# A change to a kernel

A Trainium2 kernel in Tile for eight cores. Each change is traced through the code before it is run; then its result is given, and at the end why.

## The inputs

From the reference program:

~~~python
D_MODEL = 1024
BATCH = 1
SEQ = 2048
DEPTH = 1
CTX_LEN = 256
GRID_W = 64
MIX_WIDTH = D_MODEL
CONV_WIDTH = MIX_WIDTH // 2
RG_WIDTH = MIX_WIDTH - CONV_WIDTH
CONV_K = 31
CONV_PAD = (CONV_K - 1) // 2
RG_CONV_K = 4
RG_PAD_L = RG_CONV_K // 2
RG_PAD_R = RG_CONV_K - 1 - RG_PAD_L
RG_HEADS = 8
RG_HEAD_DIM = RG_WIDTH // RG_HEADS
RG_C = 8.0
FFN_DIM = ((11 * D_MODEL // 4 + 127) // 128) * 128
FFN_CONV_K = 3
N_MOD = 6
LN_EPS = 1e-5
DEEPNORM_ALPHA = (2.0 * DEPTH) ** 0.25
DEEPNORM_BETA = (8.0 * DEPTH) ** -0.25
COL_CONV_GATE = CONV_WIDTH
COL_RG_X = 2 * CONV_WIDTH
COL_RG_GATE = 2 * CONV_WIDTH + RG_WIDTH
IN_COLS = 2 * CONV_WIDTH + 2 * RG_WIDTH
kernel_name = "hybrid_conformer_rglru_dit_trunk"
~~~

The reference program's inputs, by name, type and shape, before any split over the cores:

~~~text
x: bfloat16 [1, 2048, 1024]
c: bfloat16 [1, 1024]
ctx: bfloat16 [1, 256, 1024]
c_ctx: bfloat16 [1024]
w_ada: bfloat16 [1, 1024, 6144]
b_ada: bfloat16 [1, 6144]
w_in: bfloat16 [1, 1024, 2048]
conv_w: bfloat16 [1, 31, 512]
conv_b: bfloat16 [1, 512]
conv_ln_g: bfloat16 [1, 512]
conv_ln_b: bfloat16 [1, 512]
rg_conv_w: bfloat16 [1, 4, 512]
rg_conv_b: bfloat16 [1, 512]
rg_wa: bfloat16 [1, 2, 8, 64, 64]
rg_ba: bfloat16 [1, 2, 512]
rg_wx: bfloat16 [1, 2, 8, 64, 64]
rg_bx: bfloat16 [1, 2, 512]
rg_lambda: bfloat16 [1, 2, 512]
w_out: bfloat16 [1, 1024, 1024]
ln1_g: bfloat16 [1, 1024]
ln1_b: bfloat16 [1, 1024]
ffn_up: bfloat16 [1, 1024, 5632]
ffn_dw: bfloat16 [1, 3, 3, 5632]
ffn_dw_b: bfloat16 [1, 5632]
ffn_down: bfloat16 [1, 2816, 1024]
ln2_g: bfloat16 [1, 1024]
ln2_b: bfloat16 [1, 1024]
~~~

## The kernel

This version passes the check below. Parts that the changes do not touch are left out, as marked.

~~~python
from concourse import bass, mybir
from concourse.masks import make_identity
BF = mybir.dt.bfloat16
F32 = mybir.dt.float32
A = mybir.ActivationFunctionType
O = mybir.AluOpType
E = mybir.EngineType
G = [list(range(8))]
ALPHA = 2.0 ** 0.25
EPS = 1e-5
DBG = None
def input_shard_spec():
    s8 = ("core_a", "core_b", "hbm")
    return {
# ... lines 15 to 22 left out
        "rg_wx": (None, None, s8, None, None),
        "rg_bx": (None, None, s8),
        "rg_lambda": (None, None, s8),
        "ffn_down": (None, s8, None),
# ... lines 27 to 33 stand in the diff
        if DBG is None:
            return
        d = nc.dram_tensor(name, list(ap.shape), ap.dtype)
        nc.sync.dma_start(out=d[tuple(slice(None) for _ in ap.shape)], in_=ap)
        DBG.append(name)
    def xchg(dst, items):
        with tc.collective(replica_groups=G, shared_outs=[dst], sems=1) as cc:
            (r,) = cc.sems
            tot = 0
            for o, i, form, pat, sizes in items:
                tot += cc.remote_dma_broadcast_einops(o, i, remote_sem=r, sizes=sizes, **{form: pat})
            cc.wait_inc(r, tot, acquire=[dst])
    def a2a(dst, o, i):
        xchg(dst, [(o, i, "rearrange", "R p S c -> S p R c", None)])
    def gather(dst, o, i):
        xchg(dst, [(o, i, "repeat", "R p f -> S p R f", None)])
    pid = nc.sync.partition_id()
# ... lines 51 to 60 stand in the diff
        nc.vector.memset(eps[:], EPS)
        ones_bd = cp.tile([128, 128], BF, name="ones_bd")
# ... lines 63 to 69 left out
        WU = cp.tile([128, 8, 704], BF, name="WU")
        DW = cp.tile([128, 6, 9, 32], BF, name="DW")
        DWB = cp.tile([128, 22], F32, name="DWB")
        P3c = cp.tile([128, 32], F32, name="P3c")
# ... lines 74 to 80 stand in the diff
        def warm(func):
            nc.scalar.activation(junk[:], eps[:], func)
        with tc.sbuf_pool(name="mix", bufs=1) as mp:
# ... lines 84 to 86 left out
            wada_src = ins["w_ada"][0].rearrange("(p j) n -> p j n", j=8)
# ... lines 88 to 93 left out
            x_sb = mp.tile([128, 2, 1024], BF, name="x_sb", tag="x_sb")
            for h in range(2):
                nc.scalar.dma_start(
                    out=x_sb[64 * h : 64 * h + 64, :, :],
                    in_=ins["x"][0, 128 * h : 128 * h + 128, :].rearrange("(q t) d -> t q d", q=2),
                )
            ctx_sb = mp.tile([32, 1024], BF, name="ctx_sb")
# ... lines 101 to 108 stand in the diff
            nc.gpsimd.dma_start(out=P1d[36:37], in_=ins["rg_conv_b"][:].unsqueeze(1).to_broadcast([1, 2, 64]))
            nc.gpsimd.dma_start(out=P1d[37:38], in_=ins["rg_ba"][:])
            nc.gpsimd.dma_start(out=P1d[38:39], in_=ins["rg_bx"][:])
# ... lines 112 to 156 stand in the diff
                    for c0, n, d0 in ((0, 256, 256 * g), (256, 64, 512 + 64 * g), (320, 32, 640 + 32 * g)):
                        nc.sync.dma_start(out=WU[:, :, d0 : d0 + n], in_=up_src[:, :, g, bass.ds(pid * 352 + c0, n)])
            cc16 = mp.tile([128, 2, 8], BF, name="cc16")
            nc.scalar.activation(cc16[:], cin[:], A.Silu)
# ... lines 161 to 180 stand in the diff
                        a1p[:, 2 * m : 2 * m + 2],
# ... lines 182 to 187 left out
            for m in range(2):
# ... lines 189 to 196 stand in the diff
            CW = mp.tile([128, 2, 64], BF, name="CW")
            for p in range(2):
                for o in range(2):
                    sl = slice(64 * o, 64 * o + 64)
                    c = 31 + 2 * p + o
                    nc.vector.tensor_scalar(CW[sl, p, :], id64[sl, :], P1c[sl, c : c + 1], None, O.mult)
            sp = mp.tile([128, 4], F32, name="sp")
            nc.scalar.activation(sp[:, 0:1], P1c[:, 39:40], A.Softplus, scale=-1.0)
            nc.vector.tensor_scalar(sp[:, 1:2], sp[:, 0:1], -4.0, None, O.mult)
# ... lines 206 to 212 stand in the diff
                o, i = hT[:, k, :, 0:128], xT[:, k]
                if k % 3 == 2:
                    nc.scalar.activation(o, i, A.Identity, scale=A1f[:, 8 + k, 0:1], bias=A1f[:, k, 0:1])
# ... lines 216 to 227 left out
            nc.vector.scalar_tensor_tensor(
# ... lines 229 to 231 left out
                P1c[:, 0:31].unsqueeze(2).to_broadcast([128, 31, 64]),
                O.mult,
# ... lines 234 to 241 stand in the diff
                    for k in range(8):
                        for h in range(2):
                            mm(
                                pv[64 * h : 64 * h + 64, s, :],
                                lhsT=win[2][:, k, w0 : w0 + 64],
                                rhs=hT[:, k, h, :],
                                start=k == 0,
# ... lines 249 to 261 stand in the diff
                tot = 0
                for o in range(2):
                    for t, n, c0, cn in ((XC, 256, 128, 16), (XL, 2048, 0, 128)):
# ... lines 265 to 271 left out
                cc.wait_inc(r, tot, acquire=[XL[:], XC[:]])
# ... lines 273 to 280 stand in the diff
                        for h in range(2):
                            mm(
                                ps[64 * h : 64 * h + 64, s, :],
                                lhsT=win[w][:, k, w0 : w0 + 64],
                                rhs=hT[:, k, h, 0:128],
                                start=k == 0,
                                stop=k == 7,
# ... lines 288 to 302 stand in the diff
                        for q in range(2):
                            mm(
                                pg[64 * q : 64 * q + 64, s, :],
# ... lines 306 to 317 left out
            chunks = [(0, 256)] + [(256 + 512 * c, 512) for c in range(4)]
# ... lines 319 to 325 stand in the diff
                    b = src[:, e - n : e][:, ::-1]
                    mm(pc[0:64, 0:n], lhsT=CW[:, p, :], rhs=f, start=p == 0, stop=p == 1)
                    mm(pc[64:128, 0:n], lhsT=CW[:, p, :], rhs=b, start=p == 0, stop=p == 1)
                sl = slice(c0, c0 + n)
                nc.vector.tensor_scalar(xr[:, sl], pc[:, 0:n], P1c[:, 36:37], None, O.add)
# ... lines 331 to 338 stand in the diff
                nc.scalar.activation(av[:, sl], ta[:, sl], A.Exp, scale=sp[:, 1:2], bias=sp[:, 1:2])
                a2 = mp.tile([128, 512], F32, name="a2", bufs=2)
                nc.gpsimd.tensor_tensor(a2[:, 0:n], av[:, sl], av[:, sl], O.mult)
                ti = mp.tile([128, 512], BF, name="ti", bufs=2)
                nc.scalar.activation(ti[:, 0:n], px[:, 0:n], A.Tanh, scale=0.5, bias=hb2[:, 1:2])
                nc.scalar.activation(ta[:, sl], ta[:, sl], A.Tanh, scale=sp[:, 2:3], bias=sp[:, 2:3])
                nc.vector.scalar_tensor_tensor(u1[:, sl], ti[:, 0:n], 1.0, xr[:, sl], O.add, O.mult)
                nc.vector.scalar_tensor_tensor(ta[:, sl], a2[:, 0:n], 1.0, ta[:, sl], O.add, O.mult)
            def rg_scan(c):
                c0, n = chunks[c]
                sl = slice(c0, c0 + n)
                sq = mp.tile([128, 512], BF, name="sq", bufs=2)
                nc.scalar.activation(sq[:, 0:n], ta[:, sl], A.Sqrt, scale=0.25)
# ... lines 352 to 364 stand in the diff
                            mm(
                                cps[h][64 * q : 64 * q + 64, :],
                                lhsT=CD[64 * h : 64 * h + 64, k, :],
                                rhs=U[64 * h : 64 * h + 64, :, 64 * q + k : 64 * q + k + 64],
                                start=k == 0,
# ... lines 370 to 398 stand in the diff
            yv = mp.tile([128, 8, 2, 64], BF, name="yv")
            for h in range(2):
                nc.scalar.activation(
                    yv[:, :, h, :], cps[h][:].rearrange("p (s t) -> p s t", s=8), A.Identity, bias=P1c[:, 35:36]
                )
            YC = mp.tile([128, 8, 128], BF, name="YC")
# ... lines 405 to 416 stand in the diff
                        a2p[:, m : m + 1],
                        lhsT=wadaB[:, j, 128 * m : 128 * m + 128],
# ... lines 419 to 423 left out
            nc.gpsimd.tensor_copy(P2x[:, 0, :].rearrange("p (g c) -> p g c", g=2), P2[:, :, 256:320])
            for o in range(2):
# ... lines 426 to 432 stand in the diff
            nc.tensor.transpose(pd[:, 64:86], PB[:].rearrange("p j c -> p (j c)"), ident[0:22, 0:22])
            ysq = mp.tile([128, 8, 128], BF, name="ysq")
            hsum = mp.tile([128, 8, 128], BF, name="hsum")
# ... lines 436 to 442 stand in the diff
                    mm(ph[64 * q : 64 * q + 64, :], lhsT=ident[:, 64:128], rhs=bw[:, b, :, q, :], start=False, stop=True)
                nc.scalar.copy(hsum[:, 4 * b : 4 * b + 4, :], ph[:].rearrange("p (s c) -> p s c", s=4))
# ... lines 445 to 449 left out
            nc.vector.tensor_tensor(a2c[:], a2p[:, 0:4], P3b[:], O.add)
            gather(A2[:], A2[:], a2c[:])
            DWc = mp.tile([128, 6, 10], F32, name="DWc")
# ... lines 453 to 462 stand in the diff
            nc.scalar.activation(m2[:], st[:, 0:128], A.Square)
            var = mp.tile([128, 128], F32, name="var")
            nc.vector.scalar_tensor_tensor(var[:], m2[:], -1.0, st2[:, 0:128], O.mult, O.add)
# ... lines 466 to 468 left out
            rsb = mp.tile([128, 128], BF, name="rsb")
            nc.vector.tensor_copy(rsb[:], rs[:])
            nm = mp.tile([128, 128], BF, name="nm")
# ... lines 472 to 483 left out
            for half in range(2):
                sl = slice(4 * half, 4 * half + 4)
# ... lines 486 to 489 left out
            warm(A.Sqrt)
            hg = cp.tile([128, 8], F32, name="hg")
            hb = cp.tile([128, 8], F32, name="hb")
# ... lines 493 to 500 stand in the diff
                    id32[:].unsqueeze(1).to_broadcast([128, 9, 32]),
                    DWc[:, b, 0:9].unsqueeze(2).to_broadcast([128, 9, 32]),
# ... lines 503 to 510 stand in the diff
                    d0 = 128 * (4 * kh + k)
                    for r in range(8):
                        for q in range(2):
                            mm(
# ... lines 515 to 519 left out
                                skip_group_check=True,
                            )
# ... lines 522 to 528 stand in the diff
                        t1p[q][dh][:],
                        lhsT=ident[:],
                        rhs=ax[:, q, 512 * dh : 512 * dh + 512],
                        start=True,
                        stop=False,
                        skip_group_check=True,
                    )
            for kh in range(2):
                w_out(1, kh)
                for k in range(4):
                    kk = 4 * kh + k
                    sl = slice(128 * k, 128 * k + 128)
                    nc.vector.tensor_scalar(mixT[:, 0, kk, :], mps[0][kh][:, sl], A2f[:, kk : kk + 1], None, O.mult)
                    nc.scalar.activation(mixT[:, 1, kk, :], mps[1][kh][:, sl], A.Copy, scale=A2f[:, kk : kk + 1])
            for q in range(2):
                for kk in range(8):
                    mm(
# ... lines 546 to 550 left out
                        skip_group_check=True,
                    )
# ... lines 553 to 559 stand in the diff
                nc.vector.bn_aggr(mv[:, q, :], bst[:, q])
                nc.scalar.activation(sd[:, q, 0:1], mv[:, q, 1:2], A.Sqrt, bias=eps[:])
            def inv(q):
# ... lines 563 to 574 stand in the diff
                        nc.vector.tensor_scalar(o, i, hg[:, k : k + 1], hb[:, k : k + 1], O.mult, O.add)
# ... lines 576 to 584 left out
            for dh in range(2):
                nc.vector.tensor_scalar(
# ... lines 587 to 603 stand in the diff
                nc.gpsimd.memset(t[:, 0, :], 0.0)
                nc.gpsimd.memset(t[:, 33, :], 0.0)
# ... lines 606 to 611 stand in the diff
            def evac(o, i):
# ... lines 613 to 615 left out
                else:
# ... lines 617 to 623 stand in the diff
                            lhsT=WU[:, k, 128 * b : 128 * b + 128],
                            rhs=H2[i][:, :, k, :],
                            start=k == 0,
# ... lines 627 to 633 stand in the diff
                            ps[64 * rg : 64 * rg + 64, 0:256],
                            lhsT=WU[:, k, 640:704],
                            rhs=H2[i][:, 4 * rg : 4 * rg + 4, k, :],
# ... lines 637 to 640 left out
                if n == 0:
                    nc.vector.memset(WD[:, 0, 0:2], 0.0)
                    for j in range(4):
                        nc.sync.dma_start(
                            out=WD[32 * j : 32 * j + 32], in_=ins["ffn_down"][0].rearrange("(g p) d -> p g d", p=32)
# ... lines 646 to 653 stand in the diff
                        for j in range(4):
                            if b < 5:
                                r0 = 8 * j + dy
                                src = z[b]
                            else:
                                if j // 2 != i // 2:
                                    continue
                                r0 = 8 * (j % 2) + dy
                                src = zs
                            mm(
                                ps[i][32 * j : 32 * j + 32, :],
                                lhsT=DW[32 * i : 32 * i + 32, b, tap, :],
                                rhs=src[32 * i : 32 * i + 32, r0 : r0 + 8, dx : dx + 64],
                                start=tap == 0,
                                stop=tap == 8,
                            )
                return ps
# ... lines 671 to 674 left out
            def gmul(pu, g, ge, sl):
                nc.vector.scalar_tensor_tensor(act[sl, g, :], pu[sl], DWB[sl, g : g + 1], ge[sl], O.add, O.mult)
# ... lines 677 to 692 stand in the diff
                gmul(p5[2 * rg], 10, ge, sl)
# ... lines 694 to 788 stand in the diff
~~~

## The check

Each version is built for the chip and then run in the instruction-level simulator with its race detector on. The run must end, and the outputs must be finite and agree with the reference within bounds. A version can fail by a data race, a semaphore race, a deadlock, NaN or inf, wrong values, a read of memory that it has not written, or a refusal by the build. The simulator fills memory that was never written with NaN and refuses most reads of bytes that still belong to an earlier tile. Tile gives a tile its slot at its first write; tiles of one tag take their slots in the order in which the code first writes them, while other ready work may be reordered; a deadlock over slots is found when the kernel is built. The race detector takes semaphore waits and drains, with what follows from them, as order. Queue order serves between TensorE's matmuls and transposes, except in the row-tile case below; on another engine it does not order a compute instruction's write after an earlier compute instruction's read, whatever the distance. It also counts as data races, when nothing orders them, two engines on one PSUM bank and 32-partition quadrant, reads included; two matmuls from different row tiles of one tiling mode into one bank and quadrant; and two Pool instructions in which different Q7 cores both read or both write the same 16 partitions, the cores being counted from each operand's start partition. A wait on an engine's compute instruction covers its earlier compute instructions. Most reads of SBUF or PSUM bytes last written under another tensor's name are refused, padding included.

## Change 1, to the kernel above

~~~diff
--- before.py
+++ after.py
@@ -27,7 +27,7 @@
     }
 def kernel(tc, ins, outs):
     nc = tc.nc
-    with tc.manual_schedule(engines={E.PE, E.Activation, E.DVE}):
+    with tc.manual_schedule(engines={E.PE, E.Activation, E.DVE, E.Pool}):
         body(tc, nc, ins, outs[0])
 def body(tc, nc, ins, out):
     def dbg(name, ap):
@@ -51,10 +51,12 @@
     mm = nc.tensor.matmul
     with (
         tc.sbuf_pool(name="const", bufs=1) as cp,
-        tc.psum_pool(name="psum", bufs=8) as pp,
+        tc.psum_pool(name="psum", bufs=1) as pp,
     ):
-        def bank(nm, dt=F32, shape=None):
-            return pp.tile(shape or [128, 512], dt, name=nm, tag="ps")
+        def bank(i, dt=F32, shape=None):
+            return pp.tile(shape or [128, 512], dt, name=f"pb{i}", tag=f"pb{i}")
+        def hold(ap):
+            nc.vector.memset(ap, 0.0)
         ident = cp.tile([128, 128], BF, name="ident")
         make_identity(nc, ident[:])
         eps = cp.tile([128, 1], F32, name="eps")
@@ -74,7 +76,7 @@
         A2 = cp.tile([128, 8, 4], F32, name="A2")
         A2f = A2[:].rearrange("p r b -> p (r b)")
         LT = cp.tile([128, 4, 1024], BF, name="LT")
-        h2s = cp.tile([128, 4, 8, 64], BF, name="h2s")
+        h2s = cp.tile([128, 2, 8, 128], BF, name="h2s")
         xr1 = cp.tile([128, 2, 1024], BF, name="xr1")
         G2t = cp.tile([128, 8, 128], BF, name="G2t")
         junk = cp.tile([128, 1], F32, name="junk")
@@ -101,8 +103,16 @@
             nc.scalar.dma_start(out=ctx_sb[:], in_=ins["ctx"][0])
             win = [mp.tile([128, 8, 512], BF, name=f"win{i}", tag=f"win{i}") for i in range(4)]
             win_src = ins["w_in"][0].rearrange("(k p) n -> p k n", p=128)
-            for i in (2, 1, 0, 3):
-                nc.sync.dma_start(out=win[i][:], in_=win_src[:, :, 512 * i : 512 * i + 512])
+            def load_win(i):
+                for n in range(2):
+                    c0 = 256 * n
+                    nc.sync.dma_start(
+                        out=win[i][:, :, c0 : c0 + 256], in_=win_src[:, :, 512 * i + c0 : 512 * i + c0 + 256]
+                    )
+            load_win(2)
+            WAc = mp.tile([128, 2, 64], BF, name="WAc")
+            for g, nm in enumerate(["rg_wa", "rg_wx"]):
+                nc.sync.dma_start(out=WAc[:, g, :], in_=ins[nm][0, :, 0].rearrange("d i j -> (d i) j"))
             P1 = mp.tile([40, 128], BF, name="P1")
             P1d = P1[:].rearrange("r (q c) -> r q c", q=2)
             nc.gpsimd.dma_start(out=P1d[31:35], in_=ins["rg_conv_w"][0].unsqueeze(1).to_broadcast([4, 2, 64]))
@@ -112,45 +122,61 @@
             nc.gpsimd.dma_start(out=P1d[39:40], in_=ins["rg_lambda"][:])
             nc.gpsimd.dma_start(out=P1d[35:36], in_=ins["conv_b"][:].unsqueeze(1).to_broadcast([1, 2, 64]))
             nc.gpsimd.dma_start(out=P1d[0:31], in_=ins["conv_w"][0].unsqueeze(1).to_broadcast([31, 2, 64]))
+            XL = mp.tile([128, 2056], BF, name="XL")
+            XC = mp.tile([128, 264], BF, name="XC")
+            nc.gpsimd.memset(XL[:, 0:2], 0.0)
+            nc.gpsimd.memset(XL[:, 2048:2056], 0.0)
+            nc.gpsimd.memset(XC[:, 0:2], 0.0)
+            nc.gpsimd.memset(XC[:, 256:264], 0.0)
+            U = mp.tile([128, 8, 158], BF, name="U")
+            nc.gpsimd.memset(U[0:64, 0, 0:15], 0.0)
+            nc.gpsimd.memset(U[64:128, 7, 143:158], 0.0)
             WA = mp.tile([128, 2, 128], BF, name="WA")
             nc.vector.memset(WA[:], 0.0)
-            for g, nm in enumerate(["rg_wa", "rg_wx"]):
-                for d in range(2):
-                    nc.scalar.dma_start(out=WA[64 * d : 64 * d + 64, g, 64 * d : 64 * d + 64], in_=ins[nm][0, d, 0])
             wadaB = mp.tile([128, 8, 512], BF, name="wadaB")
-            nc.sync.dma_start(out=wadaB[:], in_=wada_src[:, :, bass.ds(2048 + pid * 512, 512)])
             P3 = mp.tile([36, 128], BF, name="P3")
-            nc.sync.dma_start(
-                out=P3[32:36, :], in_=ins["b_ada"][:, bass.ds(2048 + pid * 512, 512)].rearrange("o (m n) -> (o m) n", m=4)
-            )
-            for i, nm in enumerate(["ln1_g", "ln1_b"]):
-                nc.sync.dma_start(out=P3[8 * i : 8 * i + 8, :], in_=ins[nm][0, :].rearrange("(k p) -> k p", p=128))
-            for i, nm in enumerate(["conv_ln_g", "conv_ln_b"]):
+            P2 = mp.tile([9, 2, 352], BF, name="P2")
+            PB = mp.tile([22, 4, 32], BF, name="PB")
+            def load_params():
+                for n in range(2):
+                    c0 = 256 * n
+                    nc.sync.dma_start(
+                        out=wadaB[:, :, c0 : c0 + 256], in_=wada_src[:, :, bass.ds(2048 + c0 + pid * 512, 256)]
+                    )
                 nc.sync.dma_start(
-                    out=P3[16 + 8 * i : 24 + 8 * i, :].rearrange("r (q c) -> r q c", q=2),
-                    in_=ins[nm][0, :].rearrange("(r c) -> r c", c=64).unsqueeze(1).to_broadcast([8, 2, 64]),
-                )
-            P2 = mp.tile([9, 2, 352], BF, name="P2")
-            nc.sync.dma_start(
-                out=P2[:],
-                in_=ins["ffn_dw"][0].rearrange("a b (g c) -> (a b) g c", g=2)[:, :, bass.ds(pid * 352, 352)],
-            )
-            PB = mp.tile([22, 4, 32], BF, name="PB")
-            for g in range(2):
+                    out=P3[32:36, :],
+                    in_=ins["b_ada"][:, bass.ds(2048 + pid * 512, 512)].rearrange("o (m n) -> (o m) n", m=4),
+                )
+                for i, nm in enumerate(["ln1_g", "ln1_b"]):
+                    nc.sync.dma_start(out=P3[8 * i : 8 * i + 8, :], in_=ins[nm][0, :].rearrange("(k p) -> k p", p=128))
+                for i, nm in enumerate(["conv_ln_g", "conv_ln_b"]):
+                    nc.sync.dma_start(
+                        out=P3[16 + 8 * i : 24 + 8 * i, :].rearrange("r (q c) -> r q c", q=2),
+                        in_=ins[nm][0, :].rearrange("(r c) -> r c", c=64).unsqueeze(1).to_broadcast([8, 2, 64]),
+                    )
                 nc.sync.dma_start(
-                    out=PB[11 * g : 11 * g + 11],
-                    in_=ins["ffn_dw_b"][0, bass.ds(2816 * g + pid * 352, 352)]
-                    .rearrange("(i c) -> i c", c=32)
-                    .unsqueeze(1)
-                    .to_broadcast([11, 4, 32]),
-                )
-            WO = [mp.tile([128, 4, 1024], BF, name=f"WO{i}", tag=f"win{(2, 1, 0, 3)[i]}") for i in range(4)]
+                    out=P2[:],
+                    in_=ins["ffn_dw"][0].rearrange("a b (g c) -> (a b) g c", g=2)[:, :, bass.ds(pid * 352, 352)],
+                )
+                for g in range(2):
+                    nc.sync.dma_start(
+                        out=PB[11 * g : 11 * g + 11],
+                        in_=ins["ffn_dw_b"][0, bass.ds(2816 * g + pid * 352, 352)]
+                        .rearrange("(i c) -> i c", c=32)
+                        .unsqueeze(1)
+                        .to_broadcast([11, 4, 32]),
+                    )
             wo_src = ins["w_out"][0].rearrange("(r p) d -> p r d", p=64)
-            def load_wo(i):
+            WO = {}
+            def load_wo(i, t):
+                WO[i] = mp.tile([128, 4, 1024], BF, name=f"WO{i}", tag=t)
+                hold(WO[i][:, 0, 0:2])
                 for q in range(2):
                     nc.sync.dma_start(out=WO[i][64 * q : 64 * q + 64], in_=wo_src[:, 4 * i : 4 * i + 4, :])
             up_src = ins["ffn_up"][0].rearrange("(k p) (g n) -> p k g n", p=128, g=2)
             def load_late():
+                hold(WU[:, 0, 0:2])
+                hold(LT[:, 0, 0:2])
                 for i, nm in enumerate(["ln1_g", "ln1_b", "ln2_g", "ln2_b"]):
                     nc.sync.dma_start(out=LT[:, i, :], in_=ins[nm][:, :].to_broadcast([128, 1024]))
                 for g in range(2):
@@ -161,20 +187,20 @@
             xT = mp.tile([128, 8, 2, 128], BF, name="xT")
             ctxT = mp.tile([128, 8, 32], BF, name="ctxT")
             for q in range(2):
-                tp = bank("tp", BF, [128, 8, 128])
+                tp = bank(q, BF, [128, 8, 128])
                 for k in range(8):
                     nc.tensor.transpose(tp[:, k, :], x_sb[:, q, 128 * k : 128 * k + 128], ident[:])
                 for h in range(2):
                     nc.vector.tensor_copy(xT[:, :, h, 64 * q : 64 * q + 64], tp[:, :, 64 * h : 64 * h + 64])
-            tpc = bank("tpc", BF, [128, 8, 128])
+            tpc = bank(2, BF, [128, 8, 128])
             for k in range(8):
                 nc.tensor.transpose(tpc[:, k, 0:32], ctx_sb[:, 128 * k : 128 * k + 128], ident[0:32, 0:32])
             nc.vector.tensor_copy(ctxT[:], tpc[:, :, 0:32])
-            ptb = bank("ptb", BF, [128, 1024])
+            ptb = bank(3, BF, [128, 1024])
             nc.tensor.transpose(ptb[:, 0:2], PbA[:], ident[0:2, 0:2])
             bA = mp.tile([128, 2], F32, name="bA")
             nc.vector.tensor_copy(bA[:], ptb[:, 0:2])
-            a1p = bank("a1p")
+            a1p = bank(4)
             for m in range(2):
                 for j in range(8):
                     mm(
@@ -189,8 +215,11 @@
                 nc.vector.tensor_scalar(a1[:, 2 * m : 2 * m + 2], a1p[:, 2 * m : 2 * m + 2], bA[:, m : m + 1], None, O.add)
             A1 = mp.tile([128, 8, 4], F32, name="A1")
             gather(A1[:], A1[:], a1[:])
+            for i in (1, 0):
+                hold(win[i][:, 0, 0:512:256])
+                load_win(i)
             A1f = A1[:].rearrange("p r (b c) -> p (r b) c", b=2)
-            pt1 = bank("pt1", BF, [128, 1024])
+            pt1 = bank(5, BF, [128, 1024])
             nc.tensor.transpose(pt1[:, 0:40], P1[:], ident[0:40, 0:40])
             P1c = mp.tile([128, 40], F32, name="P1c")
             nc.vector.tensor_copy(P1c[:], pt1[:, 0:40])
@@ -206,7 +235,12 @@
             nc.vector.tensor_scalar(sp[:, 2:3], sp[:, 0:1], 4.0, None, O.mult)
             hb2 = mp.tile([128, 2], F32, name="hb2")
             nc.vector.tensor_scalar(hb2[:], P1c[:, 37:39], 0.5, None, O.mult)
+            for d in range(2):
+                sl = slice(64 * d, 64 * d + 64)
+                nc.vector.tensor_copy(WA[sl, :, sl], WAc[sl])
             warm(A.Tanh)
+            ax = mp.tile([128, 2, 1024], BF, name="ax")
+            nc.vector.tensor_scalar(ax[:], x_sb[:], ALPHA, None, O.mult)
             hT = mp.tile([128, 8, 2, 144], BF, name="hT")
             nc.vector.tensor_scalar(A1f[:, 8:16, :], A1f[:, 8:16, :], 1.0, None, O.add)
             for k in range(8):
@@ -234,8 +268,8 @@
                 O.mult,
             )
             rx = mp.tile([128, 8, 144], BF, name="rx")
-            for s0, n in ((0, 3), (3, 3), (6, 2)):
-                ps = bank("rxp")
+            for g, (s0, n) in enumerate(((0, 3), (3, 3), (6, 2))):
+                ps = bank(g)
                 pv = ps[:, 0:432].rearrange("p (s c) -> p s c", s=3)
                 for s in range(n):
                     w0 = 64 * (s0 + s)
@@ -249,13 +283,6 @@
                                 stop=k == 7,
                             )
                 nc.scalar.copy(rx[:, s0 : s0 + n, :], pv[:, 0:n, :])
-            load_wo(0)
-            XL = mp.tile([128, 2056], BF, name="XL")
-            XC = mp.tile([128, 264], BF, name="XC")
-            nc.gpsimd.memset(XL[:, 0:2], 0.0)
-            nc.gpsimd.memset(XL[:, 2048:2056], 0.0)
-            nc.gpsimd.memset(XC[:, 0:2], 0.0)
-            nc.gpsimd.memset(XC[:, 256:264], 0.0)
             pat = "R (h p) S c -> S p R h c"
             with tc.collective(replica_groups=G, shared_outs=[XL[:], XC[:]], sems=1) as cc:
                 (r,) = cc.sems
@@ -273,8 +300,8 @@
             us = mp.tile([128, 8, 128], BF, name="us")
             tg = mp.tile([128, 8, 128], BF, name="tg")
             pcg = {}
-            def proj_h(w, half, nm):
-                ps = bank(nm).rearrange("p (s c) -> p s c", s=4)
+            def proj_h(w, half, b):
+                ps = bank(b).rearrange("p (s c) -> p s c", s=4)
                 for s in range(4):
                     w0 = 64 * (4 * half + s)
                     for k in range(8):
@@ -288,15 +315,15 @@
                             )
                 return ps
             def cg(half):
-                pcg[half] = proj_h(1, half, "pg")
+                pcg[half] = proj_h(1, half, 3)
                 nc.scalar.activation(tg[:, 4 * half : 4 * half + 4, :], pcg[half], A.Tanh, scale=0.5)
             def cv(half):
-                ps = proj_h(0, half, "pv")
+                ps = proj_h(0, half, 4)
                 sl = slice(4 * half, 4 * half + 4)
                 nc.vector.scalar_tensor_tensor(us[:, sl, :], tg[:, sl, :], 1.0, ps, O.add, O.mult)
             pgate = {}
             def gate_mm(half):
-                pg = bank("prg").rearrange("p (s c) -> p s c", s=4)
+                pg = bank(half).rearrange("p (s c) -> p s c", s=4)
                 for s in range(4):
                     w0 = 64 * (4 * half + s)
                     for k in range(8):
@@ -319,7 +346,7 @@
             def rg_conv(c):
                 c0, n = chunks[c]
                 src, t0, T = (XC, 0, 256) if c0 == 0 else (XL, c0 - 256, 2048)
-                pc = bank("pc")
+                pc = bank((5, 6, 7, 0, 1)[c])
                 for p in range(2):
                     f = src[:, t0 + 2 * p : t0 + 2 * p + n]
                     e = T - t0 + 2 * p
@@ -331,8 +358,8 @@
             def rg_gates(c):
                 c0, n = chunks[c]
                 sl = slice(c0, c0 + n)
-                pa = bank("pa")
-                px = bank("px")
+                pa = bank((2, 6, 0, 2, 6)[c])
+                px = bank((5, 7, 1, 5, 7)[c])
                 mm(pa[:, 0:n], lhsT=WA[:, 0, :], rhs=xr[:, sl], start=True, stop=True)
                 mm(px[:, 0:n], lhsT=WA[:, 1, :], rhs=xr[:, sl], start=True, stop=True)
                 nc.scalar.activation(ta[:, sl], pa[:, 0:n], A.Tanh, scale=0.5, bias=hb2[:, 0:1])
@@ -352,13 +379,10 @@
                 nc.vector.tensor_tensor(u1[:, sl], u1[:, sl], sq[:, 0:n], O.mult)
                 init = 0.0 if c0 == 0 else hs[:, c0 - 1 : c0]
                 nc.vector.tensor_tensor_scan(hs[:, sl], av[:, sl], u1[:, sl], init, O.mult, O.add)
-            U = mp.tile([128, 8, 158], BF, name="U")
-            nc.gpsimd.memset(U[0:64, 0, 0:15], 0.0)
-            nc.gpsimd.memset(U[64:128, 7, 143:158], 0.0)
             cps = []
             def conv_taps(k0, k1):
                 if not cps:
-                    cps.extend([bank("cv0"), bank("cv1")])
+                    cps.extend([bank(3), bank(4)])
                 for k in range(k0, k1):
                     for h in range(2):
                         for q in range(2):
@@ -370,29 +394,32 @@
                                 stop=k == 30,
                             )
             cg(0)
+            for c in range(5):
+                rg_conv(c)
+                if c == 0:
+                    hold(win[3][:, 0, 0:512:256])
+                    load_win(3)
+                    hold(wadaB[:, 0, 0:512:256])
+                    load_params()
             cv(0)
-            rg_conv(0)
-            rg_conv(1)
+            rg_gates(0)
             cg(1)
-            rg_gates(0)
-            load_wo(1)
+            rg_gates(1)
             cv(1)
-            load_wo(2)
             a2a(U[:], U[:, :, 15:143], us[:])
-            rg_gates(1)
-            rg_conv(2)
+            rg_gates(2)
             nc.vector.tensor_copy(U[64:128, :, 0:15], U[0:64, :, 128:143])
             nc.vector.tensor_copy(U[0:64, :, 143:158], U[64:128, :, 15:30])
             nc.vector.tensor_copy(U[0:64, 1:8, 0:15], U[64:128, 0:7, 128:143])
             nc.vector.tensor_copy(U[64:128, 0:7, 143:158], U[0:64, 1:8, 15:30])
-            rg_gates(2)
-            rg_conv(3)
-            conv_taps(0, 8)
+            load_wo(0, "win2")
+            load_wo(1, "win1")
+            load_wo(2, "win0")
+            conv_taps(0, 5)
             rg_gates(3)
-            rg_conv(4)
-            conv_taps(8, 16)
+            conv_taps(5, 15)
             rg_gates(4)
-            conv_taps(16, 31)
+            conv_taps(15, 31)
             warm(A.Sqrt)
             for c in range(5):
                 rg_scan(c)
@@ -405,12 +432,12 @@
             a2a(YC[:], YC[:], yv[:].rearrange("p s h t -> p s (h t)"))
             gate_mm(0)
             gate_mm(1)
-            load_wo(3)
-            load_late()
-            pt3 = bank("pt3", BF, [128, 1024])
-            nc.tensor.transpose(pt3[:, 0:36], P3[:], ident[0:36, 0:36])
+            load_wo(3, "win3")
+            pd = bank(2, BF, [128, 1024])
+            pt3 = pd[:, 128:164]
+            nc.tensor.transpose(pt3, P3[:], ident[0:36, 0:36])
             P3b = mp.tile([128, 4], F32, name="P3b")
-            a2p = bank("a2p")
+            a2p = bank(5)
             for m in range(4):
                 for j in range(8):
                     mm(
@@ -426,7 +453,6 @@
                 nc.gpsimd.tensor_copy(
                     P2x[:, 1, 64 * o : 64 * o + 64].rearrange("p (g c) -> p g c", g=2), P2[:, :, 320:352]
                 )
-            pd = bank("pd", BF, [128, 1024])
             blocks = [P2[:, 0, 0:128], P2[:, 0, 128:256], P2[:, 1, 0:128], P2[:, 1, 128:256], P2x[:, 0, :], P2x[:, 1, :]]
             for b in range(6):
                 nc.tensor.transpose(pd[:, 10 * b : 10 * b + 9], blocks[b], ident[0:9, 0:9])
@@ -436,7 +462,7 @@
             fw = hs[:, 256:L].rearrange("p (b sh q t) -> p b sh q t", b=2, sh=8, q=2)
             bw = hs[:, 256:L][:, ::-1].rearrange("p (b sh q t) -> p b sh q t", b=2, sh=8, q=2)
             for b in range(2):
-                ph = bank("ph")
+                ph = bank(6 + b)
                 for q in range(2):
                     mm(ph[64 * q : 64 * q + 64, :], lhsT=ident[:, 0:64], rhs=fw[:, b, :, q, :], start=True, stop=False)
                 for q in range(2):
@@ -453,10 +479,10 @@
             nc.vector.tensor_copy(DWc[:, :, 0:9], pd[:, 0:60].rearrange("p (b r) -> p b r", r=10)[:, :, 0:9])
             nc.vector.tensor_copy(DWB[:], pd[:, 64:86])
             nc.vector.tensor_tensor(ysq[:], YC[:], YC[:], O.mult)
-            st = bank("cst")
+            st = bank(3)
             for r in range(8):
                 mm(st[:, 0:128], lhsT=ones_bd[:], rhs=YC[:, r, :], start=r == 0, stop=r == 7)
-            st2 = bank("cst2")
+            st2 = bank(4)
             for r in range(8):
                 mm(st2[:, 0:128], lhsT=ones_bd[:], rhs=ysq[:, r, :], start=r == 0, stop=r == 7)
             m2 = mp.tile([128, 128], F32, name="m2")
@@ -493,8 +519,6 @@
             nc.vector.scalar_tensor_tensor(hg[:], A2f[:, 16:24], 1.0, P3c[:, 0:8], O.add, O.mult)
             nc.vector.scalar_tensor_tensor(hb[:], A2f[:, 16:24], 1.0, P3c[:, 8:16], O.add, O.mult)
             nc.vector.tensor_tensor(hb[:], hb[:], A2f[:, 8:16], O.add)
-            ax = mp.tile([128, 2, 1024], BF, name="ax")
-            nc.gpsimd.tensor_scalar(ax[:], x_sb[:], ALPHA, None, O.mult)
             for b in range(6):
                 nc.gpsimd.tensor_tensor(
                     DW[:, b],
@@ -503,8 +527,9 @@
                     O.mult,
                 )
             nc.gpsimd.tensor_copy(G2t[:], A2f[:, 24:32].unsqueeze(2).to_broadcast([128, 8, 128]))
-            nc.gpsimd.tensor_scalar(LT[:, 0:2, :], LT[:, 0:2, :], ALPHA, None, O.mult)
-            mps = [[bank("mx") for _ in range(2)] for _ in range(2)]
+            load_late()
+            nc.vector.tensor_scalar(LT[:, 0:2, :], LT[:, 0:2, :], ALPHA, None, O.mult)
+            mps = [[bank(2), bank(5)], [bank(6), bank(7)]]
             def w_out(grp, kh):
                 y = ycv if grp == 0 else yrg
                 for k in range(4):
@@ -522,7 +547,7 @@
             w_out(0, 0)
             w_out(0, 1)
             mixT = mp.tile([128, 2, 8, 128], BF, name="mixT")
-            t1p = [[bank("t1p") for _ in range(2)] for _ in range(2)]
+            t1p = [[bank(0), bank(1)], [bank(3), bank(4)]]
             for q in range(2):
                 for dh in range(2):
                     mm(
@@ -553,7 +578,7 @@
             bst = mp.tile([128, 2, 2, 6], F32, name="bst")
             mv = mp.tile([128, 2, 2], F32, name="mv")
             sd = mp.tile([128, 2, 3], F32, name="sd")
-            xh = mp.tile([128, 2, 1024], BF, name="xh")
+            xh = cp.tile([128, 2, 1024], BF, name="xh")
             def stats(q):
                 for dh in range(2):
                     nc.vector.bn_stats(bst[:, q, dh, :], t1p[q][dh][:])
@@ -563,12 +588,11 @@
                 nc.vector.reciprocal(sd[:, q, 1:2], sd[:, q, 0:1])
                 nc.vector.scalar_tensor_tensor(sd[:, q, 2:3], mv[:, q, 0:1], -1.0, sd[:, q, 1:2], O.mult, O.mult)
             def h2_out(q):
-                tp = bank("h2p", BF, [128, 8, 128])
+                tp = bank((2, 5)[q], BF, [128, 8, 128])
                 for k in range(8):
                     nc.tensor.transpose(tp[:, k, :], xh[:, q, 128 * k : 128 * k + 128], ident[:])
                 for k in range(8):
-                    o = h2s[:, q::2, k, :]
-                    i = tp[:, k, :].rearrange("p (h t) -> p h t", h=2)
+                    o, i = h2s[:, q, k, :], tp[:, k, :]
                     if k % 2:
                         nc.scalar.activation(o, i, A.Identity, scale=hg[:, k : k + 1], bias=hb[:, k : k + 1])
                     else:
@@ -587,17 +611,16 @@
                     xh[:, 1, 512 * dh : 512 * dh + 512], t1p[1][dh][:], sd[:, 1, 1:2], sd[:, 1, 2:3], O.mult, O.add
                 )
             h2_out(1)
-            for q in range(2):
-                nc.gpsimd.tensor_tensor(xr1[:, q], xh[:, q], LT[:, 0, :], O.mult)
-                nc.gpsimd.tensor_tensor(xr1[:, q], xr1[:, q], LT[:, 1, :], O.add)
-            dbg("xh", xh[:])
         with tc.sbuf_pool(name="ffn", bufs=1) as fp:
             HH = [fp.tile([128, 2, 8, 512], BF, name="H2", tag="H2", bufs=2) for _ in range(2)]
             order = (0, 2, 1, 3)
             H2 = {}
-            for n, i in enumerate(order):
-                H2[i] = HH[n // 2][:, n % 2].rearrange("p R (k c) -> p R k c", k=8)
-                gather(HH[n // 2][:, n % 2], HH[n // 2][:, n % 2], h2s[:, i].rearrange("p k t -> p (k t)"))
+            def h2_gather(n):
+                i = order[n]
+                v = HH[n // 2][:, n % 2].rearrange("p R (k c) -> p R k c", k=8)
+                H2[i] = v
+                xchg(v, [(v, h2s[:, i % 2, :, 64 * (i // 2) : 64 * (i // 2) + 64], "repeat", "R p k t -> S p R k t", None)])
+            h2_gather(0)
             z = [fp.tile([128, 34, 66], BF, name=f"z{b}") for b in range(5)]
             zs = fp.tile([128, 18, 66], BF, name="zs")
             for t in z:
@@ -606,6 +629,11 @@
                 nc.gpsimd.memset(t[:, :, 0:1], 0.0)
                 nc.gpsimd.memset(t[:, :, 65:66], 0.0)
             nc.gpsimd.memset(zs[:], 0.0)
+            for n in range(1, 4):
+                h2_gather(n)
+            for q in range(2):
+                nc.gpsimd.tensor_tensor(xr1[:, q], xh[:, q], LT[:, 0, :], O.mult)
+                nc.gpsimd.tensor_tensor(xr1[:, q], xr1[:, q], LT[:, 1, :], O.add)
             act = fp.tile([128, 11, 512], BF, name="act")
             WD = fp.tile([128, 11, 1024], BF, name="WD")
             cnt = [0]
@@ -617,7 +645,7 @@
                     nc.vector.tensor_copy(o, i)
             for n, i in enumerate(order):
                 for b in range(5):
-                    ps = bank("up")
+                    ps = bank((6 * n + b) % 8)
                     for k in range(8):
                         mm(
                             ps[:],
@@ -627,7 +655,7 @@
                             stop=k == 7,
                         )
                     evac(z[b][:, 1 + i : 33 : 4, 1:65], ps[:].rearrange("p (R t) -> p R t", R=8))
-                ps = bank("ups")
+                ps = bank((6 * n + 5) % 8)
                 for k in range(8):
                     for rg in range(2):
                         mm(
@@ -646,8 +674,8 @@
                         )
             nc.vector.tensor_copy(zs[0:64, 17, 1:65], zs[64:128, 1, 1:65])
             nc.vector.tensor_copy(zs[64:128, 0, 1:65], zs[0:64, 16, 1:65])
-            def conv_block(b):
-                ps = [bank("dwp") for _ in range(4)]
+            def conv_block(b, b0):
+                ps = [bank(b0 + i) for i in range(4)]
                 for tap in range(9):
                     dy, dx = divmod(tap, 3)
                     for i in range(4):
@@ -677,16 +705,16 @@
             full = slice(0, 128)
             warm(A.Gelu_apprx_tanh)
             for ub, gb in ((0, 2), (1, 3)):
-                pg = conv_block(gb)
+                pg = conv_block(gb, 0)
                 ges = [gelu(pg[i], 4 * ub + i, full) for i in range(4)]
-                pu = conv_block(ub)
+                pu = conv_block(ub, 4)
                 for i in range(4):
                     gmul(pu[i], 4 * ub + i, ges[i], full)
-            p4 = conv_block(4)
+            p4 = conv_block(4, 0)
             ges = [gelu(p4[2 + i], 8 + i, full) for i in range(2)]
             for i in range(2):
                 gmul(p4[i], 8 + i, ges[i], full)
-            p5 = conv_block(5)
+            p5 = conv_block(5, 4)
             for rg in range(2):
                 sl = slice(64 * rg, 64 * rg + 64)
                 ge = gelu(p5[2 * rg + 1], 10, sl)
@@ -694,95 +722,118 @@
             warm(A.Sqrt)
             dbg("act", act[:])
             actv = act[:].rearrange("p g (r t) -> p g r t", r=8)
-            def down(rows, n, part):
+            def down(rows, n, half, part, b0):
                 per = 512 // (2 * n)
                 pv = part[:].rearrange("p (j c) k t -> p j k c t", j=4)
-                for d0 in range(0, 8, per):
-                    ps = [bank("dn") for _ in range(4)]
+                for d0 in range(0, 4, per):
+                    ps = [bank(b0 + j) for j in range(4)]
+                    b0 = 4 - b0
                     psv = [p[:].rearrange("p (k m) -> p k m", k=per) for p in ps]
                     for dd in range(per):
+                        d = 4 * half + d0 + dd
                         for g in range(11):
                             for j in range(4):
                                 sl = slice(32 * j, 32 * j + 32)
                                 mm(
                                     psv[j][:, dd, :],
-                                    lhsT=WD[sl, g, 128 * (d0 + dd) : 128 * (d0 + dd) + 128],
+                                    lhsT=WD[sl, g, 128 * d : 128 * d + 128],
                                     rhs=actv[sl, g, rows, :],
                                     start=dd == 0 and g == 0,
                                     stop=dd == per - 1 and g == 10,
                                     skip_group_check=True,
                                 )
                     for j in range(4):
-                        for c in range(2):
-                            pass
                         o = pv[:, j, d0 : d0 + per]
                         i = psv[j].rearrange("p k (c t) -> p k c t", c=2)
                         if j % 2:
                             nc.scalar.copy(o, i)
                         else:
                             nc.vector.tensor_copy(o, i)
-            def tail(rsb, n, res, idt, store):
-                w = 8 * n
-                s1 = fp.tile([128, 4, w], BF, name=f"s1_{n}", tag="s1")
-                nc.vector.tensor_tensor(s1[:], rsb[:, 0:4], rsb[:, 4:8], O.add)
-                nc.vector.tensor_tensor(s1[:, 0:2], s1[:, 0:2], s1[:, 2:4], O.add)
-                nc.vector.tensor_tensor(s1[:, 0], s1[:, 0], s1[:, 1], O.add)
-                s1v = s1[:, 0].rearrange("p (k t) -> p k t", k=8)
-                nc.vector.tensor_tensor(s1v, s1v, G2t[:, :, 0:n], O.mult)
-                t2 = [bank("t2") for _ in range(2)]
-                for dh in range(2):
-                    mm(
-                        t2[dh][0:n, :],
-                        lhsT=idt,
-                        rhs=res[:, 512 * dh : 512 * dh + 512],
-                        start=True,
-                        stop=False,
-                        skip_group_check=True,
+            class Chunk:
+                def __init__(self, rows, n, res, idt, store, tb, tag):
+                    self.rows, self.n, self.res, self.idt, self.store, self.tb = rows, n, res, idt, store, tb
+                    self.part, self.rsb = [], []
+                    for h in range(2):
+                        self.part.append(fp.tile([128, 8, 4, n], BF, name=f"part{n}", tag="part" + tag, bufs=2))
+                        self.rsb.append(fp.tile([128, 8, 4 * n], BF, name=f"rsb{n}", tag="rsb" + tag, bufs=2))
+                    self.s1 = fp.tile([128, 8, n], BF, name=f"s1{n}", bufs=2)
+                def down(self, h, b0):
+                    down(self.rows, self.n, h, self.part[h], b0)
+                    a2a(self.rsb[h][:], self.rsb[h][:], self.part[h][:].rearrange("p s k t -> p s (k t)"))
+                def reduce(self, h):
+                    n, r = self.n, self.rsb[h]
+                    w = fp.tile([128, 4, 4 * n], BF, name=f"w{n}", tag="w", bufs=2)
+                    nc.vector.tensor_tensor(w[:], r[:, 0:4], r[:, 4:8], O.add)
+                    nc.vector.tensor_tensor(w[:, 0:2], w[:, 0:2], w[:, 2:4], O.add)
+                    nc.vector.tensor_tensor(w[:, 0], w[:, 0], w[:, 1], O.add)
+                    ks = slice(4 * h, 4 * h + 4)
+                    nc.vector.tensor_tensor(
+                        self.s1[:, ks, :], w[:, 0].rearrange("p (k t) -> p k t", k=4), G2t[:, ks, 0:n], O.mult
                     )
-                for k in range(8):
-                    mm(
-                        t2[k // 4][0:n, 128 * (k % 4) : 128 * (k % 4) + 128],
-                        lhsT=s1v[:, k, :],
-                        rhs=ident[:],
-                        start=False,
-                        stop=k % 4 == 3,
-                        skip_group_check=True,
-                    )
-                bs = fp.tile([128, 2, 6], F32, name="bs", bufs=2)
-                v2 = fp.tile([128, 2], F32, name="v2", bufs=2)
-                s2 = fp.tile([128, 3], F32, name="s2", bufs=2)
-                for dh in range(2):
-                    nc.vector.bn_stats(bs[0:n, dh, :], t2[dh][0:n, :])
-                nc.vector.bn_aggr(v2[0:n], bs[0:n])
-                nc.scalar.activation(s2[0:n, 0:1], v2[0:n, 1:2], A.Sqrt, bias=eps[0:n])
-                nc.vector.reciprocal(s2[0:n, 1:2], s2[0:n, 0:1])
-                nc.vector.scalar_tensor_tensor(s2[0:n, 2:3], v2[0:n, 0:1], -1.0, s2[0:n, 1:2], O.mult, O.mult)
-                fs = fp.tile([128, 1024], BF, name="fs", bufs=2)
-                nc.scalar.activation(fs[0:n, 512:1024], t2[1][0:n, :], A.Identity, scale=s2[0:n, 1:2], bias=s2[0:n, 2:3])
-                nc.vector.tensor_scalar(
-                    fs[0:n, 0:512], t2[0][0:n, :], s2[0:n, 1:2], s2[0:n, 2:3], O.mult, O.add
-                )
-                nc.vector.tensor_tensor(fs[0:n], fs[0:n], LT[0:n, 2, :], O.mult)
-                nc.vector.tensor_tensor(fs[0:n], fs[0:n], LT[0:n, 3, :], O.add)
-                FN = fp.tile([n, 8, 1024], BF, name=f"FN{n}", tag="H2" if n == 64 else "FN", bufs=2 if n == 64 else 1)
-                gather(FN[:], FN[:], fs[0:n])
-                store(FN)
+                def finish(self):
+                    n = self.n
+                    t2 = [bank(self.tb + i) for i in range(2)]
+                    bs = fp.tile([128, 2, 6], F32, name="bs", bufs=2)
+                    v2 = fp.tile([128, 2], F32, name="v2", bufs=2)
+                    s2 = fp.tile([128, 3], F32, name="s2", bufs=2)
+                    for dh in range(2):
+                        mm(
+                            t2[dh][0:n, :],
+                            lhsT=self.idt,
+                            rhs=self.res[:, 512 * dh : 512 * dh + 512],
+                            start=True,
+                            stop=False,
+                            skip_group_check=True,
+                        )
+                    for dh in range(2):
+                        for k in range(4):
+                            mm(
+                                t2[dh][0:n, 128 * k : 128 * k + 128],
+                                lhsT=self.s1[:, 4 * dh + k, :],
+                                rhs=ident[:],
+                                start=False,
+                                stop=k == 3,
+                                skip_group_check=True,
+                            )
+                        nc.vector.bn_stats(bs[0:n, dh, :], t2[dh][0:n, :])
+                    nc.vector.bn_aggr(v2[0:n], bs[0:n])
+                    nc.scalar.activation(s2[0:n, 0:1], v2[0:n, 1:2], A.Sqrt, bias=eps[0:n])
+                    nc.vector.reciprocal(s2[0:n, 1:2], s2[0:n, 0:1])
+                    nc.vector.scalar_tensor_tensor(s2[0:n, 2:3], v2[0:n, 0:1], -1.0, s2[0:n, 1:2], O.mult, O.mult)
+                    fs = fp.tile([128, 2, 512], BF, name="fs", bufs=2)
+                    fh = [fs[0:n, 0], fs[0:n, 1]]
+                    nc.scalar.activation(fh[1], t2[1][0:n, :], A.Identity, scale=s2[0:n, 1:2], bias=s2[0:n, 2:3])
+                    nc.vector.tensor_scalar(fh[0], t2[0][0:n, :], s2[0:n, 1:2], s2[0:n, 2:3], O.mult, O.add)
+                    for dh in range(2):
+                        sl = slice(512 * dh, 512 * dh + 512)
+                        nc.vector.tensor_tensor(fh[dh], fh[dh], LT[0:n, 2, sl], O.mult)
+                        nc.vector.tensor_tensor(fh[dh], fh[dh], LT[0:n, 3, sl], O.add)
+                    FN = fp.tile([n, 8, 1024], BF, name=f"FN{n}", tag="H2" if n == 64 else "FN", bufs=2 if n == 64 else 1)
+                    gather(FN[:], FN[:], fs[0:n].rearrange("p a b -> p (a b)"))
+                    self.store(FN)
             ov = out[0].rearrange("(R h q t) d -> h q t R d", h=2, q=2, t=64)
-            part0 = fp.tile([128, 8, 8, 128], BF, name="part0", tag="H2", bufs=2)
-            rsb0 = fp.tile([128, 8, 1024], BF, name="rsb0", tag="H2", bufs=2)
-            partb = [fp.tile([128, 8, 8, 64], BF, name="partb", bufs=2) for _ in range(2)]
-            rsbb = [fp.tile([128, 8, 512], BF, name="rsbb", bufs=2) for _ in range(2)]
             def store0(FN):
                 for h in range(2):
                     nc.sync.dma_start(out=ov[h, 0], in_=FN[64 * h : 64 * h + 64])
             def store1(h):
                 return lambda FN: nc.sync.dma_start(out=ov[h, 1], in_=FN[:])
-            down(slice(0, 8, 2), 128, part0)
-            a2a(rsb0[:], rsb0[:], part0[:].rearrange("p s k t -> p s (k t)"))
-            down(slice(1, 8, 4), 64, partb[0])
-            a2a(rsbb[0][:], rsbb[0][:], partb[0][:].rearrange("p s k t -> p s (k t)"))
-            tail(rsb0, 128, xr1[:, 0], ident[:], store0)
-            down(slice(3, 8, 4), 64, partb[1])
-            a2a(rsbb[1][:], rsbb[1][:], partb[1][:].rearrange("p s k t -> p s (k t)"))
-            tail(rsbb[0], 64, xr1[0:64, 1], ident[0:64, 0:64], store1(0))
-            tail(rsbb[1], 64, xr1[64:128, 1], ident[64:128, 64:128], store1(1))
+            ch = [
+                Chunk(slice(0, 8, 2), 128, xr1[:, 0], ident[:], store0, 0, "A"),
+                Chunk(slice(1, 8, 4), 64, xr1[0:64, 1], ident[0:64, 0:64], store1(0), 2, "B"),
+                Chunk(slice(3, 8, 4), 64, xr1[64:128, 1], ident[64:128, 64:128], store1(1), 4, "C"),
+            ]
+            ch[0].down(0, 0)
+            ch[0].down(1, 0)
+            ch[1].down(0, 0)
+            ch[0].reduce(0)
+            ch[1].down(1, 4)
+            ch[0].reduce(1)
+            ch[2].down(0, 0)
+            ch[2].down(1, 4)
+            ch[0].finish()
+            ch[1].reduce(0)
+            ch[1].reduce(1)
+            ch[1].finish()
+            ch[2].reduce(0)
+            ch[2].reduce(1)
+            ch[2].finish()
~~~

### Trace

1. Hunks in order.
- `manual_schedule` gains `E.Pool`, so Pool's order becomes the code's order.
- PSUM goes from one tag "ps" with 8 slots to eight tags `pb0`..`pb7` with one slot each. `hold` is a DVE memset.
- `h2s` becomes [128,2,8,128], the same 4096 bytes per partition.
- `win` loads are split in halves, with 2 first, then 1 and 0 after the A1 gather, then 3 after `rg_conv(0)`. `WAc` is new.
- `XL`, `XC` and `U` memsets move up. Parameter loads move into `load_params`, and `load_wo` takes a tag.
- Mix phase: explicit banks, a new order of `rg_conv`/`rg_gates`, `ax` moved to DVE early, `pt3` made a view of `pd`, and `load_late` moved after `DW`.
- `xh` moves to `cp`, and the `xr1` arithmetic moves into the ffn phase.
- FFN: gathers are re-sliced and banks numbered. `down` works on halves, and class `Chunk` has tiles `part`, `rsb`, `s1`, `w`, `fs` and `FN`.

2. Do one-slot bank tags make a cycle in the mix phase?
- Bank 0 runs `tp` q=0, `rx` g=0, `rg_conv(3)`, `rg_gates(2)` pa, `gate_mm(0)`, `t1p[0][0]`.
- Bank 5 runs `pt1`, `rg_conv(0)`, px(0), px(3), `a2p`, `mps[0][1]`, `h2_out(1)`.
- In `rg_conv` the reader `nc.vector.tensor_scalar(xr[:, sl], pc[:, 0:n], ...)` stands beside the matmuls. All five convs are written before `rg_gates(0)` takes bank 5, so its reader is earlier on DVE.
- Banks 3 and 4 carry `cg`/`cv` twice, then `cps` at `conv_taps(0, 5)`, after `cv(1)`. `yv` drains `cps` before `st` and `st2` take the banks.
- The readers of `pgate` are in omitted lines. Printed lines show no cycle.

3. Is `pt3 = pd[:, 128:164]` safe next to the `pd` transposes? Columns 0:60, 64:86 and 128:164 are disjoint. PE transposes and DVE reads meet in one bank, but it is one tensor, and same-bank accesses of two engines within a tensor are serialised. The 36 and 22 counts are even. The count of 9 at `10 * b` fills its pad column with zero, in line with the Trainium skill's PSUM page on 2-byte transposes writing in pairs. No damage there.

4. Who writes the newly read bytes?
- `WA` is zeroed on DVE, then `nc.vector.tensor_copy(WA[sl, :, sl], WAc[sl])` for d=0,1 fills both diagonal blocks. `WAc` holds "(d i) j", 128 rows of 64.
- `ax` reads `x_sb`, loaded at the start.
- The DVE scaling of `LT[:, 0:2, :]` follows `load_late()` in code, so its dependence on the DMA is recorded.
- `hold(win[i][:, 0, 0:512:256])` writes columns 0 and 256, which the two half loads then overwrite. All have writers.

5. Is the `h2s` reindexing right? `h2_out(q)` writes `h2s[:, q, k, :]` with 128 columns (h, t). The old write put h into index q+2h. The gather for i reads `h2s[:, i % 2, :, 64 * (i // 2) : ...]`, so i=3 reads q=1, h=1. This equals the old block 3.

6. FFN banks: n=0 uses 0..5, n=1 uses 6,7,0,1,2,3, n=3 uses 2..7. `conv_block(gb, 0)` and `conv_block(ub, 4)` alternate. Row tile i writes only `ps[i]`, so each row tile has its own bank.

7. `down` by hand.
- n=128: `per` = 512/256 = 2, with d0=0 on banks 0-3 and d0=2 on banks 4-7. With half=1 the last d is 4+2+1=7.
- n=64: `per` = 4, one trip.
- `part` is [128,8,4,n], viewed p j k c t; `o = pv[:, j, d0 : d0 + per]` matches `psv` shaped p k c t. Indices hold.
- `finish` takes banks 0,1, then 2,3, then 4,5, after their evacuations.

8. Does the FFN phase still fit in SBUF? Previously `part0` and `rsb0` had `tag="H2"` and reused the two 16384-byte H2 slots. Now `part` and `rsb` have tags "partA".."partC" and "rsbA".."rsbC" with `bufs=2`, so growth is large and must be summed. Bytes per partition in `fp`:
- H2: 2·8·512·2 = 16384, two slots, 32768.
- FN for n=128: 8·1024·2 = 16384.
- z: 34·66·2 = 4488, five of them, 22440. zs: 2376.
- act: 11264. WD: 22528.
- partA: 8·4·128·2 = 8192, two slots, 16384. rsbA: 16384.
- partB, rsbB, partC, rsbC: 4096 times two slots each, 8192 each, 32768.
- s1128: 2048 times 2 = 4096. s164: 1024 times 2 = 2048.
- w: 4·512·2 = 4096, two slots, 8192. fs: 2048 times 2 = 4096.
Running sum: 32768+16384 = 49152; with z and zs 73968; with act and WD 107760; with part and rsb 173296; with s1 179440; with w and fs 191728. `bs`, `v2`, `s2` and the unseen gelu tile come on top.

9. `cp` stays open around `fp`. Printed members: ident and ones_bd 512, WU 11264, DW 3456, DWB 88, P3c 128, A2 128, LT 8192, h2s 4096, xr1 4096, G2t 2048, hg, hb, eps and junk 72, and now xh 2·1024·2 = 4096. Sum 38176. Constants in omitted lines add more.

10. Total at least 191728 + 38176 = 229904 bytes. The Trainium skill's SBUF page gives 224 KiB active per partition, 229376 bytes, and about 208 KiB, 212992 bytes, once the DMA-descriptor scratch is taken out. The sum exceeds the usable figure by 16912 bytes and even the active size by 528.

11. Could any counted slot be unreal? s1128 has one tile in two slots; dropping the spare leaves 227856, still 14864 over 212992. The mix pool is closed here, so it was not counted. The tags differ, so they cannot share slots, and both tiles of each part/rsb tag are created and used.

12. Does the earlier version fit by the same count? H2 32768, FN 16384, z and zs 24816, act and WD 33792, partb and rsbb 32768, s1 8192, fs 4096: 152816. `cp` without xh is 34080. The total, 186896, lies under 212992 and leaves room for the unseen tiles. The change adds 43008: 32768 from part/rsb, 6144 from s1 and w together over the old s1, 4096 from xh. The method agrees with the passing code.

13. Remaining places. `xr1` on Pool reads `xh` and `LT` from `cp`, written earlier; the second op at each q reads the same partitions the first wrote, so each core reads its own. `s1` is fully written by `reduce(0)` and `reduce(1)` before each `finish`. No earlier fault appears.

14. Weighing: bank order, indices and data flow close on the printed lines. The SBUF sum of `const` and `ffn` overruns the partition on every schedule, and it is met when the pools are placed, before any simulation. The forecast is a refusal by the build for lack of space.

Verdict before the run: the build refuses it (chance of passing: 10 in 100).

### Result

The version was refused by the build.

~~~text
ValueError: Not enough space for pool "ffn" with 193.625 kb per partition, max_allocated=0 in MemoryType.SB. There was 170.3125 kb per partition left
Pool allocated at kernel.py:614
~~~

## Trying a fix

Steps 8 to 10 found it: the new Chunk tiles and the separate FN slot give "ffn" 193.625 kb against 170.3125 kb left. A repair must save 23.3125 kb: 16 kb by FN in H2, 8 kb by one part tag for the 64-row chunks.

~~~diff
--- before.py
+++ after.py
@@ -755,5 +755,5 @@
                     self.part, self.rsb = [], []
                     for h in range(2):
-                        self.part.append(fp.tile([128, 8, 4, n], BF, name=f"part{n}", tag="part" + tag, bufs=2))
+                        self.part.append(fp.tile([128, 8, 4, n], BF, name=f"part{n}", tag=f"part{n}", bufs=2))
                         self.rsb.append(fp.tile([128, 8, 4 * n], BF, name=f"rsb{n}", tag="rsb" + tag, bufs=2))
                     self.s1 = fp.tile([128, 8, n], BF, name=f"s1{n}", bufs=2)
@@ -809,5 +809,5 @@
                         nc.vector.tensor_tensor(fh[dh], fh[dh], LT[0:n, 2, sl], O.mult)
                         nc.vector.tensor_tensor(fh[dh], fh[dh], LT[0:n, 3, sl], O.add)
-                    FN = fp.tile([n, 8, 1024], BF, name=f"FN{n}", tag="H2" if n == 64 else "FN", bufs=2 if n == 64 else 1)
+                    FN = fp.tile([n, 8, 1024], BF, name=f"FN{n}", tag="H2", bufs=2)
                     gather(FN[:], FN[:], fs[0:n].rearrange("p a b -> p (a b)"))
                     self.store(FN)
~~~

The pool falls by 24 kb to 169.625 kb, leaving 0.6875 kb. The third FN waits for store0, and the ch[2] parts wait for the sends of the ch[1] parts; neither wait depends on later code, so no slot cycle appears. The rsb tiles keep their own slots. The remaining risk is a race or wrong value that the refusal hid, in the Pool order or the reused banks. Chance of passing: 66 in 100.

The patched version passed the check.

The run confirms that `FN` in the H2 slots and one `part` tag for the 64-row chunks bring the pool in, and that no slot cycle arises; the version was not run on a chip. The patch cures the fault. It adds waits: `ch[2]`'s evacuations wait for `ch[1]`'s sends, and the third `FN` for `store0`. Of the 24 kb saved, 16 come from the separate `FN` slot, which the version before the change had too. No other place needs mending.

## Why change 1 failed

The rule comes from the code and the build's message: each tag reserves `bufs` slots of its largest tile, whether or not their uses overlap in time, and the pools open together must fit. Before the change `part0` and `rsb0` had `tag="H2"` and took over the two slots of the gathered tiles, so chunk 0's exchange cost no space of its own. Change 1 gives these tiles the tags `partA` and `rsbA`, 32 kb in all; `s1` and `w` take 6 kb more than the old `s1`, and `xh` takes 4 kb in the pool that stays open around "ffn".

On a chip. The build refuses this version, so no program exists and nothing reaches a chip.

The trace in hindsight. Steps 8 to 10 decided the case and hold. Step 8's 191728 is a floor: the message's 198272 is 6544 more. Rounding the tile sizes up to 32 bytes and adding `bs`, `v2` and `s2` gives 400; the other 6144 is likely the `gelu` tiles in left-out lines. The result settles step 11's doubt over the spare `s1` slot: without its 2048 the pool would still be 21824 bytes too large. Step 2's finding on the banks rested partly on left-out readers of `pgate`; this build stop does not test it, but the patched version, which keeps those banks, passed.

To carry over. When a change adds tags or slots, enlarges a tag's largest tile or moves tiles out of a shared tag, add `bufs` times the largest tile for every tag of the pool, and compare it with what the pools still open leave.
